# A change to a kernel

A Trainium2 kernel in raw Bass. Each change is traced through the code before it is run; then its result is given, and at the end why.

## The inputs

From the reference program:

~~~python
D_MODEL = 1024
BATCH = 1
SEQ = 256
DEPTH = 2
GDN_HEADS = 4
GDN_HEAD_DIM = 128
GDN_WIDTH = GDN_HEADS * GDN_HEAD_DIM
GDN_CONV = 4
GDN_CHUNK = 64
RWKV_HEADS = 8
RWKV_HEAD_DIM = 64
RWKV_WIDTH = RWKV_HEADS * RWKV_HEAD_DIM
RWKV_W_LORA = 64
RWKV_A_LORA = 64
RWKV_G_LORA = 128
RWKV_IN = 3 * RWKV_WIDTH + RWKV_W_LORA + RWKV_A_LORA + RWKV_G_LORA
SB_HEADS = 8
SB_HEAD_DIM = 64
SB_WIDTH = SB_HEADS * SB_HEAD_DIM
SB_BLOCK = 128
N_BRANCH = 3
IN_SPLITS = (3 * GDN_WIDTH, GDN_WIDTH, GDN_HEADS, GDN_HEADS, RWKV_IN, 3 * SB_WIDTH, N_BRANCH * D_MODEL)
D_IN = 3 * GDN_WIDTH + GDN_WIDTH + 2 * GDN_HEADS + RWKV_IN + 3 * SB_WIDTH + N_BRANCH * D_MODEL
D_FF_DENSE = 2816
N_EXPERTS = 8
TOP_K = 2
D_FF_EXPERT = 3584
N_DENSE_LAYERS = (DEPTH + 1) // 2
N_MOE_LAYERS = DEPTH // 2
RMS_EPS = 1e-6
GN_EPS = 64e-5
L2_EPS = 1e-6
kernel_name = "hybrid_gdn_rwkv7_stickbreak_moe"
~~~

The reference program's inputs, by name, type and shape:

~~~text
x: float32 [1, 256, 1024]
norm_mix_g: float32 [2, 1024]
w_in: float32 [2, 1024, 8456]
gdn_conv_w: float32 [2, 4, 1536]
gdn_a_log: float32 [2, 4]
gdn_dt_bias: float32 [2, 4]
gdn_norm_g: float32 [2, 128]
rwkv_mu: float32 [2, 1792]
rwkv_w0: float32 [2, 512]
rwkv_w2: float32 [2, 64, 512]
rwkv_a0: float32 [2, 512]
rwkv_a2: float32 [2, 64, 512]
rwkv_g2: float32 [2, 128, 512]
rwkv_k_k: float32 [2, 512]
rwkv_k_a: float32 [2, 512]
rwkv_r_k: float32 [2, 8, 64]
rwkv_ln_g: float32 [2, 512]
rwkv_ln_b: float32 [2, 512]
w_branch_gdn: float32 [2, 512, 1024]
w_branch_rwkv: float32 [2, 512, 1024]
w_branch_sb: float32 [2, 512, 1024]
w_out: float32 [2, 1024, 1024]
norm_ffn_g: float32 [2, 1024]
ffn_w_gate: float32 [1, 1024, 2816]
ffn_w_up: float32 [1, 1024, 2816]
ffn_w_down: float32 [1, 2816, 1024]
router_w: float32 [1, 1024, 8]
moe_w_gate: float32 [1, 8, 1024, 3584]
moe_w_up: float32 [1, 8, 1024, 3584]
moe_w_down: float32 [1, 8, 3584, 1024]
final_norm_g: float32 [1024]
~~~

## The kernel

This version passes the check below. Parts that the changes do not touch are left out, as marked.

~~~python
import math
from contextlib import ExitStack
import concourse.bass as bass
from concourse import mybir
F32 = mybir.dt.float32
I32 = mybir.dt.int32
ALU = mybir.AluOpType
ACT = mybir.ActivationFunctionType
AX_X = mybir.AxisListType.X
P = 128
D = 1024
KD = D // P
T = 256
NT = T // P
# ... lines 15 to 22 left out
FFD, FFE, NE = 2816, 3584, 8
# ... lines 24 to 27 left out
CAP = 80
MAX_PASSES = 2 * T // CAP + NE
MIN_PASSES = -(-2 * T // CAP)
# ... lines 31 to 47 left out
    def by(self, ins, n=1):
# ... lines 49 to 54 left out
def build(nc, a, out):
    ctx = ExitStack()
    with ctx:
# ... lines 58 to 66 left out
        x = sb("x", [P, NT, D])
        hn = sb("hn", [P, NT, D])
        hnT = sb("hnT", [P, KD, T])
        oT = sb("oT", [P, 3, GH, T])
        ident = sb("ident", [P, P])
# ... lines 72 to 75 left out
        before = sb("before", [P, P])
# ... lines 77 to 85 left out
        slots_iota = sb("slots_iota", [P, CAP])
# ... lines 87 to 95 left out
        stat = sb("stat", [P, 64])
# ... lines 97 to 110 left out
        def down_slot(n):
            lo = 2 * KH * HSLOT
            return pool[:, lo + 2 * n * D:lo + min(2 * n + (3 if n == 2 else 2), FB) * D].rearrange("p (f n) -> p f n", n=D)
        assert 2 * KH * HSLOT + FB * D <= MRING * SLOT
        banks = [ctx.enter_context(nc.psum_tensor(f"bank{i}", [P, 512], F32)) for i in range(8)]
        proj, B = banks[:2], banks[2:]
# ... lines 117 to 155 left out
        Av = region(512).rearrange("p (t j n) -> p t j n", t=NT, j=2)
        RU = region(512).rearrange("p (t j n) -> p t j n", t=NT, j=2)
        RC = region(512).rearrange("p (t j n) -> p t j n", t=NT, j=2)
        WcT = region(512).rearrange("p (b t j n) -> p b t j n", b=2, t=NT, j=2)
        Z = region(NCH * 256).rearrange("p (c j n) -> p c j n", c=NCH, j=2)
        Ec = region(16).rearrange("p (t j n) -> p t j n", t=NT, j=2)
        Dc = region(8).rearrange("p (j n) -> p j n", j=2)
        sv = region(1024).rearrange("p (t n) -> p t n", t=NT)
        sv_end = top[0]
        assert sv_end + 1024 <= hl_at
        KR = hn[:, 0, :].rearrange("p (t j k n) -> p t j k n", t=NT, j=2, k=2)
        BK = hn[:, 1, :].rearrange("p (t j k n) -> p t j k n", t=NT, j=2, k=2)
        y_tok = oT[:, 2].rearrange("p h t -> p (h t)").rearrange("p (t n) -> p t n", t=NT)
        top[0] = shared
        absz = region(1536).rearrange("p (b n) -> p b n", b=4)
        sp = region(1536).rearrange("p (b n) -> p b n", b=4)
        att = region(1536).rearrange("p (b n) -> p b n", b=4)
        top[0] = max(top[0], 2 * KH * HSLOT + FB * D)
        open_gate = region(OPEN * 2 * T).rearrange("p (m s t) -> p m s t", m=OPEN, s=2)
        mT_at = top[0]
        mT = region(KD * T).rearrange("p (j t) -> p j t", j=KD)
        gate = region(1024).rearrange("p (b n) -> p b n", b=2)
        mtmp = region(1024, sv_end).rearrange("p (b n) -> p b n", b=2)
        top[0] = MRING * SLOT
# ... lines 180 to 185 stand in the diff
        sel = region(NT * CAP).rearrange("p (t n) -> p t n", t=NT)
        selw = region(NT * CAP).rearrange("p (t n) -> p t n", t=NT)
        selwT = region(T)
        ye = hnT[:, 0:4, :].rearrange("p k t -> p (k t)")
        fgain = hnT[:, 4:8, :].rearrange("p k t -> p (k t)")
        rt = region(NT * 16 * NE).rearrange("p (t k e) -> p t k e", t=NT, k=16)
        rs = region(64)
        table = region(32)
        selb = region(NT * CAP).rearrange("p (t n) -> p t n", t=NT)
        pass_expert = sb("pass_expert", [1, 32], I32)
        upto = region(NE * NE).rearrange("p (e f) -> p e f", e=NE)
        steps_of = region(max(NE * NE, 16 * NE))
        vec_loaded = [sem(f"vec{l}_loaded") for l in range(DEPTH)]
        par_loaded = sem("par_loaded")
        x_loaded = [sem(f"x{t}_loaded") for t in range(NT)]
        fgain_loaded = sem("fgain_loaded")
        ident_ready = sem("ident_ready")
        consts_ready = sem("consts_ready")
        pool_step = sem("pool_step")
        vec_mm = sem("vec_mm")
        vec_ready = sem("vec_ready")
        slot_loaded = [sem(f"slot{i}_loaded") for i in range(MRING)]
        hid_loaded, dwn_loaded = slot_loaded[0:2 * KH], slot_loaded[2 * KH:2 * KH + 3]
        hid_used = sem("hidden_used")
        dwn_used = sem("down_used")
        out_stored = sem("out_stored")
# ... lines 212 to 226 left out
        for l in range(DEPTH):
# ... lines 228 to 245 left out
            if l == 0:
# ... lines 247 to 249 left out
                for f in range(0, FFD, SW):
                    it["ffn"].append((
                        add_load(tiled(a["ffn_w_gate"][0])[:, :, f:f + SW], (KD, SW), FFN_SLOTS),
                        add_load(tiled(a["ffn_w_up"][0])[:, :, f:f + SW], (KD, SW), FFN_SLOTS),
                        add_load(tiled(a["ffn_w_down"][0][f:f + SW, :]), (SW // P, D), FFN_SLOTS)))
# ... lines 255 to 360 left out
        xo_mm = sig("xo_mm", 4)
        xo_ready = sig("xo_ready", 4)
        ff_mm = sig("ff_mm", 22)
        ff_silu = sig("ff_silu", 22)
        ff_ready = sig("ff_ready", 22)
        down_mm = sig("down_mm", 12)
        fx_ready = sig("fx_ready", 2)
        once = [ff_mm, ff_silu, ff_ready, down_mm, fx_ready]
        logit_mm = sem("logit_mm")
        oneh_ready = sem("oneh_ready")
        rank_mm = sem("rank_mm")
        passes_ready = sem("passes_ready")
        sel_ready = sem("sel_ready")
        gather_mm = sem("gather_mm")
        xg_ready = sem("xg_ready")
        selT_mm = sem("selT_mm")
        selT_ready = sem("selT_ready")
        he_silu, he_ready, hid_mm, dwn_mm = ff_silu.handle, ff_ready.handle, proj_mm.handle, down_mm.handle
        ye_ready = sem("ye_ready")
        sc_mm = sem("sc_mm")
        sc_added = sem("sc_added")
        fin_ready = sem("fin_ready")
        frms_ready = sem("frms_ready")
        margin_ready = sem("margin_ready")
# ... lines 385 to 390 stand in the diff
            return ap.rearrange("p (m h n) -> p m h n", h=2, n=1 << b)[:, :, h, :]
        def rep(ap, n):
            return ap.unsqueeze(1).to_broadcast([ap.shape[0], n, ap.shape[1]])
        gate_at = lambda m: 21 + m if m < OPEN else 21 + 2 * m
        branch_at = lambda m: 21 + OPEN + m if m < OPEN else 22 + 2 * m
        norm_bank = lambda t, q: (B[4], B[5], B[0], B[1])[2 * t + q]
        freed = {}
        hid_base = DEPTH * proj_mm.per_layer
        ff_base = ff_ready.per_layer
        down_base = down_mm.per_layer
        block = ctx.enter_context(nc.Block())
        @block.gpsimd
        def _(gp):
            steps = [0]
            def link(ins):
                steps[0] += 1
                ins.then_inc(pool_step, 1)
                gp.wait_ge(pool_step, steps[0])
            def keep(dst, src, pattern, base, mult, op, fill=0.0):
                link(gp.affine_select(out=dst, in_=src, pattern=pattern, compare_op=op, fill=fill, base=base,
                                      channel_multiplier=mult))
            for i, v in enumerate((RMS_EPS, L2_EPS, GN_EPS)):
                link(gp.memset(eps_c[:, i:i + 1], v))
            link(gp.memset(ones[:], 1.0))
            gp.affine_select(out=ident[:], in_=ones[:], pattern=[[-1, P]], compare_op=ALU.is_equal, fill=0.0, base=0,
# ... lines 416 to 428 left out
            folded(eye[:], ident)
# ... lines 430 to 459 left out
            link(gp.iota(slots_iota[:], pattern=[[1, CAP]], base=0, channel_multiplier=0,
# ... lines 461 to 498 left out
        def _(pe):
# ... lines 500 to 585 left out
            def transposes_of_hn(l, half, t):
                xnorm_ready.wait(pe, l, 2 * half + t + 1)
                for q in range(2):
                    for k in range(4):
                        ins = pe.transpose(norm_bank(t, q)[:, k * P:(k + 1) * P],
                                           hn[:, t, (4 * q + k) * P:(4 * q + k + 1) * P], ident[:])
# ... lines 592 to 628 left out
            def deltanet(l, steps):
# ... lines 630 to 650 left out
                g = stat[:, 0:8]
# ... lines 652 to 659 left out
                for kind in range(2):
                    for t in range(NT):
                        for h in range(GH):
                            ins = pe.transpose(B[4 * kind + t][:, h * P:(h + 1) * P],
                                               qkv[:, 4 + 4 * kind + h, t * P:(t + 1) * P], ident[:])
# ... lines 665 to 738 left out
                for t in range(NT):
                    on_ready.wait(pe, l, t + 1)
                    for h in range(GH):
                        ins = pe.transpose(B[2 + t][:, h * P:(h + 1) * P], on[:, t, h, :], ident[:])
                    onT_mm.by(ins)
            def rwkv(l, projections, steps, gates):
# ... lines 745 to 770 left out
                for q in range(2):
# ... lines 772 to 781 left out
                    for t in range(NT):
                        for k in range(2):
# ... lines 784 to 789 left out
                            for s in range(2):
                                for j in range(2):
                                    ins = pe.transpose(bank[:, (2 * s + j) * P:(2 * s + j + 1) * P], srcs[s](j), ident[:])
# ... lines 793 to 882 left out
                for t in range(NT):
                    for j in range(RP):
                        ins = pe.transpose(B[1 + t][:, j * P:(j + 1) * P], y_tok[:, t, j * P:(j + 1) * P], ident[:])
# ... lines 886 to 1021 left out
            def routing():
# ... lines 1023 to 1029 left out
                    if t == 0:
                        xo_ready.wait(pe, 1, 2)
                        transposes_of_hn(1, 1, 1)
                ins.then_inc(logit_mm, 1)
                pe.wait_ge(oneh_ready, 1)
                oh = [rt[:, t, 0, :] for t in range(NT)]
                mm(B[5][:, 0:NE], before[:], oh[0], start=True, stop=True)
                mm(B[5][:, NE:2 * NE], before[:], oh[1], start=True, stop=False)
                mm(B[5][:, NE:2 * NE], ones[:], oh[0], start=False, stop=True)
                mm(B[5][:, 2 * NE:3 * NE], ones[:], oh[0], start=True, stop=False)
                mm(B[5][:, 2 * NE:3 * NE], ones[:], oh[1], start=False, stop=True).then_inc(rank_mm, 1)
            def columns_mm(bank, cs, w, rhs, start, stop):
                for h in range(2):
                    rows = slice(64 * h, 64 * h + 64)
                    ins = mm(bank[rows, cs], w[:, rows], rhs, start=start, stop=stop, skip_group_check=True)
                return ins
            def gather(i):
                pe.wait_ge(sel_ready, i + 1)
                for k in range(KD):
                    cs = slice((k % 4) * CAP, (k % 4 + 1) * CAP)
                    for t in range(NT):
                        ins = columns_mm(B[k // 4], cs, hn[:, t, k * P:(k + 1) * P], sel[:, t, :],
                                         start=(t == 0), stop=(t == NT - 1))
                    if k % 4 == 3:
# ... lines 1054 to 1060 stand in the diff
                pe.wait_ge(xg_ready, 1)
                selection_rows(0)
                pe.wait_ge(passes_ready, 1)
                n_pass = pe.value_load(pass_expert[0:1, 0:1], min_val=MIN_PASSES, max_val=MAX_PASSES)
                groups = (range(0, SPLIT), range(SPLIT, FB))
                hidden_banks = ((B[2], B[3]), (proj[0], proj[1]))
                with pe.Fori(0, n_pass) as i:
                    pe.wait_ge(xg_ready, i * 2 + 2)
                    pe.wait_ge(selT_ready, i + 1)
                    for half in range(2):
                        mm(B[4 + half][0:CAP, :], zeros[:, 0:CAP], zeros[:, :], start=True, stop=False,
                           skip_group_check=True)
                    with pe.Fori(0, NR) as j:
                        def slot_tiles(n, g):
                            kk, s = n // 2, n % 2
                            for k in range(2):
                                for f in groups[g]:
                                    at = f - groups[g][0]
                                    ins = columns_mm(hidden_banks[g][s], slice(at * CAP, (at + 1) * CAP),
                                                     hidden_slot(n)[:, k, f * P:(f + 1) * P], xgT[:, 2 * kk + k, :],
                                                     start=(kk == 0 and k == 0 and at == 0),
                                                     stop=(kk == KH - 1 and k == 1))
                            return ins
                        def hidden_arrived(n):
                            pe.wait_ge(hid_loaded[n], i * (16 * NR) + j * 16 + 16 * (slot_count[n] + 1))
                        def hidden():
# ... lines 1087 to 1091 left out
                            pe.wait_ge(sc_added, i * 4 + 4)
# ... lines 1093 to 1098 left out
                            n = 2 * KH - 2
                            hidden_arrived(n)
                            slot_tiles(n, 0)
                            hidden_arrived(n + 1)
                            slot_tiles(n + 1, 0).then_inc(hid_mm, 1)
                            slot_tiles(n, 1).then_inc(hid_used, 1)
                            slot_tiles(n + 1, 1).then_inc(hid_used, 1)
                        def down(g):
                            pe.wait_ge(he_ready, i * (2 * NR) + j * 2 + (ff_base + g + 3))
                            for f in groups[g]:
                                n, at = min(f // 2, 2), f - 2 * min(f // 2, 2)
                                if at == 0:
                                    pe.wait_ge(dwn_loaded[n],
                                               i * (16 * NR) + j * 16 + 16 * (slot_count[2 * KH + n] + 1))
                            for half in range(2):
                                for f in groups[g]:
                                    n, at = min(f // 2, 2), f - 2 * min(f // 2, 2)
                                    ins = mm(B[4 + half][0:CAP, :], heT[:, f, :],
                                             down_slot(n)[:, at, half * 512:half * 512 + 512], start=False, stop=False,
                                             skip_group_check=True)
                                if g == 1:
                                    ins.then_inc(dwn_mm, 1)
                                elif half == 1:
                                    ins.then_inc(dwn_used, 1)
# ... lines 1123 to 1131 stand in the diff
                                pe.wait_ge(ye_ready, i * 2 + (max(half, t) + 1))
# ... lines 1133 to 1140 stand in the diff
            pe.wait_ge(ident_ready, 1)
            for l in range(DEPTH):
                first_projections(l)
                rw_steps, sb_steps, gate_steps = rwkv_projections(l), sb_projections(l), gate_projections(l)
                deltanet(l, rw_steps)
                rwkv(l, rw_steps, sb_steps, gate_steps)
                attention(l, gate_steps)
                merge(l, gate_steps)
                if l == 0:
                    dense_ffn(l)
                else:
                    routing()
                    experts()
        @block.scalar
        def _(act):
            steps = [0]
            def link(ins):
                steps[0] += 1
                ins.then_inc(act_step, 1)
                act.wait_ge(act_step, steps[0])
            A = act.activation
            def ln_exp_tables():
                act.preload_act_table_set("natural_log_exp_and_others")
            def rms(l, half):
                ln_exp_tables()
                for t in range(NT):
# ... lines 1167 to 1172 left out
                    ins = A(hn[:, t, :], x[:, t, :], ACT.Square, accum_out=stat[:, 32 + t:33 + t])
                    link(ins)
                    link(A(stat[:, 34 + t:35 + t], stat[:, 32 + t:33 + t], ACT.Ln, scale=1.0 / D, bias=eps_c[:, 0:1]))
                    rms_ready.by(A(stat[:, 36 + t:37 + t], stat[:, 34 + t:35 + t], ACT.Exp, scale=-0.5))
            def stage_steps(l, first, n, i0):
                for i in range(n):
# ... lines 1179 to 1181 left out
                    raw_ready.by(A(stage[:, (i0 + i) % 2, :, 4:260],
                                   proj_view(l, first + i), ACT.Copy))
                    yield
            def sb_steps(l):
                for i in range(4):
                    proj_mm.wait(act, l, 15 + i + 1)
                    qk_ready.by(A(qkT[:, 2 * i:2 * i + 2, :], proj_view(l, 15 + i), ACT.Copy,
                                  scale=0.125 if i < 2 else 1.0))
                    yield
                for t in range(NT):
                    proj_mm.wait(act, l, 19 + t + 1)
                    sv_ready.by(A(sv[:, t, :], proj[(l * proj_mm.per_layer + 19 + t) % 2][:, :], ACT.Copy))
# ... lines 1194 to 1199 left out
            def solver(l, run):
                for g in range(2):
                    x0_mm.wait(act, l, 2 * run + g + 1)
                    x0_ready.by(A(XX[:, g, 0], B[2 + g][:, 0:T].rearrange("p (i n) -> p i n", i=4), ACT.Copy))
                for b in range(1, 6):
                    for g in range(2):
                        n = 10 * run + 2 * (b - 1) + g
                        y_mm.wait(act, l, n + 1)
                        y_ready.by(A(Y[:, 4 * g:4 * g + 4, :], B[g][:, 0:T].rearrange("p (i n) -> p i n", i=4), ACT.Copy))
            def deltanet(l, raws):
# ... lines 1210 to 1217 left out
                square_ready.by(A(square[:, :, :], qkv[:, 0:8, :], ACT.Square))
# ... lines 1219 to 1221 left out
                A(stat[:, 60:64], head_scalars[:, l, 0, :], ACT.Exp)
                ba_abs.wait(act, l, 1)
                link(A(sc[:, 16:32], sc[:, 16:32], ACT.Exp, scale=-1.0))
# ... lines 1225 to 1243 left out
                for t in range(NT):
# ... lines 1245 to 1247 left out
                    uw_ready.by(A(U[:, t], B[t][:, :].rearrange("p (h n) -> p h n", h=GH), ACT.Copy))
                for t in range(NT):
                    uw_mm.wait(act, l, 2 + t + 1)
                    uw_ready.by(A(wT[:, t], B[2 + t][:, :].rearrange("p (t h n) -> p t h n", t=NT, h=GH), ACT.Copy,
                                  scale=-1.0))
                for t in range(NT):
                    o_mm.wait(act, l, t + 1)
                    osq_ready.by(A(on[:, t], B[t][:, :].rearrange("p (h n) -> p h n", h=GH), ACT.Square))
# ... lines 1256 to 1258 left out
                    link(A(stat[:, 44 + 4 * t:48 + 4 * t], stat[:, 44 + 4 * t:48 + 4 * t], ACT.Ln, scale=1.0 / P,
                           bias=eps_c[:, 0:1]))
                    ors_ready.by(A(stat[:, 44 + 4 * t:48 + 4 * t], stat[:, 44 + 4 * t:48 + 4 * t], ACT.Exp, scale=-0.5))
            def rwkv(l, raws, sbs):
# ... lines 1263 to 1284 left out
                krs_ready.by(A(rsq[:, :, :], rsq[:, :, :], ACT.Exp, scale=-0.5))
                all_of(raws)
                for q in range(2):
                    for t in range(NT):
                        for j in range(2):
# ... lines 1290 to 1295 left out
                            A(E[:, t, j, 2, :], bank[:, 0:P], ACT.Exp, scale=-1.0)
# ... lines 1297 to 1300 left out
                    for t in range(NT):
                        for k in range(2):
                            bank = (B[4], B[5], B[0], B[1])[2 * t + k]
                            tk_mm.wait(act, l, 4 * q + 2 * t + k + 1)
                            if k == 0:
                                A(TK[:, t, 0, :], bank[:, 0:T], ACT.Copy)
                                tk_ready.by(A(TK[:, t, 1, :], bank[:, T:2 * T], ACT.Copy, scale=-1.0))
                            else:
                                tk_ready.by(A(TK[:, t, 2:4, :], bank[:, :].rearrange("p (k n) -> p k n", k=2), ACT.Copy))
# ... lines 1310 to 1312 left out
                    av_ready.by(A(Av[:, :, :, :], B[0][:, :].rearrange("p (t j n) -> p t j n", t=NT, j=2), ACT.Copy))
                    rw_mm.wait(act, l, 2 * q + 1)
                    for b in range(2):
                        rw_ready.by(A(WcT[:, b], B[2 + b][:, 0:T].rearrange("p (t j n) -> p t j n", t=NT, j=2), ACT.Copy))
                    rw_mm.wait(act, l, 2 * q + 2)
                    rw_ready.by(A(RU[:, :, :, :], B[1][:, :].rearrange("p (t j n) -> p t j n", t=NT, j=2), ACT.Copy))
                    for t in range(NT):
                        ry_mm.wait(act, l, 2 * q + t + 1)
                        ry_ready.by(A(y_tok[:, t, q * T:(q + 1) * T], (B[5], B[0])[t][:, 0:T], ACT.Copy))
# ... lines 1322 to 1324 left out
                ysq_ready.by(A(ysq[:, :, :], y_tok[:, :, :], ACT.Square))
                yvar_ready.wait(act, l, 1)
                link(A(sc[:, 160:176], sc[:, 160:176], ACT.Ln, scale=1.0 / 64, bias=eps_c[:, 2:3]))
                yrs_ready.by(A(sc[:, 160:176], sc[:, 160:176], ACT.Exp, scale=-0.5))
            def attention(l):
                ob_ready.wait(act, l, 2)
                def log1p(h):
# ... lines 1332 to 1335 left out
                    link(A(absz[:, h % 4, :], absz[:, h % 4, :], ACT.Exp, scale=-1.0))
# ... lines 1337 to 1340 left out
                for j in range(4):
# ... lines 1342 to 1350 left out
                    oc_ready.by(A(oT[:, 2, j, :], B[4 + j % 2][:, 0:T], ACT.Copy))
# ... lines 1352 to 1366 left out
            for l in range(DEPTH):
                rms(l, 0)
                act.wait_ge(vec_ready, l + 1)
                raws, sbs = stage_steps(l, 8, 7, 6), sb_steps(l)
                deltanet(l, raws)
                rwkv(l, raws, sbs)
                attention(l)
                merge(l)
                rms(l, 1)
                if l == 0:
                    dense_ffn(l)
            act.wait_ge(margin_ready, 1)
            A(rs[:, 8:10], rs[:, 4:6], ACT.Exp).then_inc(marg_exp, 1)
            act.wait_ge(passes_ready, 1)
            n_pass = act.value_load(pass_expert[0:1, 0:1], min_val=MIN_PASSES, max_val=MAX_PASSES)
            with act.Fori(0, n_pass) as i:
                for r in range(NR):
                    act.wait_ge(hid_mm, i * NR + (hid_base + r + 1))
                    A(sge[:, 0:SPLIT, :], B[2][:, 0:SPLIT * CAP].rearrange("p (f n) -> p f n", f=SPLIT),
                      ACT.Silu).then_inc(he_silu, 1)
                    act.wait_ge(hid_used, i * (2 * KH * NR) + (2 * KH * (r + 1)))
                    A(sge[:, SPLIT:FB, :], proj[0][:, 0:(FB - SPLIT) * CAP].rearrange("p (f n) -> p f n", f=FB - SPLIT),
                      ACT.Silu).then_inc(he_silu, 1)
                for half in range(2):
# ... lines 1391 to 1402 stand in the diff
            def link(ins):
                steps[0] += 1
                ins.then_inc(dve_step, 1)
                v.wait_ge(dve_step, steps[0])
            tt, ts, stt = v.tensor_tensor, v.tensor_scalar, v.scalar_tensor_tensor
            heads = lambda bank: bank.rearrange("p (h n) -> p h n", h=4)
            def vec(l, row, n=1):
                return vecs[:, l, row:row + n]
            def scaled(l, half, t):
                rms_ready.wait(v, l, 2 * half + t + 1)
                xnorm_ready.by(ts(hn[:, t, :], x[:, t, :], stat[:, 36 + t:37 + t], None, ALU.mult))
            def turned(l, half, t):
                for q in range(2):
                    hnT_mm.wait(v, l, 4 * half + 2 * t + q + 1)
                    hnT_ready.by(tt(hnT[:, 4 * q:4 * q + 4, t * P:(t + 1) * P], heads(norm_bank(t, q)[:, :]),
                                    over(vec(l, (V_NMG, V_NFG)[half] + 4 * q, 4), P), ALU.mult))
            def lerp_steps(l):
                for at, i in enumerate(RW_ORDER):
                    raw_ready.wait(v, l, 6 + at + 1)
                    b = (6 + at) % 2
                    link(tt(hl[:, 2 * i:2 * i + 2, :], stage[:, b, :, 3:259], stage[:, b, :, 4:260], ALU.subtract))
                    for s in range(2):
                        ins = stt(hl[:, 2 * i + s, :], hl[:, 2 * i + s, :], vec(l, V_MU + 2 * i + s),
                                  stage[:, b, s, 4:260], ALU.mult, ALU.add)
# ... lines 1427 to 1451 left out
            def deltanet(l, lerps):
                link(v.memset(stage[:, :, :, 0:4], 0.0))
                for i in range(6):
                    raw_ready.wait(v, l, i + 1)
                    for tap in range(4):
                        for s in range(2):
# ... lines 1458 to 1460 left out
                            if tap == 0:
                                ins = ts(qkv[:, j, :], src, w, None, ALU.mult)
                            else:
                                ins = stt(qkv[:, j, :], src, w, qkv[:, j, :], ALU.mult, ALU.add)
# ... lines 1465 to 1474 left out
                link(ts(w[:, 1], ba[:, :, 0:4], -1.0, None, ALU.mult))
                ba_abs.by(stt(sc[:, 16:32], sc[:, 0:16], -1.0, sc[:, 0:16], ALU.mult, ALU.max))
                ba_ln.wait(v, l, 1)
                link(stt(sc[:, 32:48], sc[:, 0:16], 0.0, sc[:, 16:32], ALU.max, ALU.add))
                sp3 = sc[:, 32:48].rearrange("p (k t h) -> p k t h", k=2, t=NT)
                g_ready.by(stt(stat[:, 0:8].rearrange("p (t h) -> p t h", t=NT), sp3[:, 0], -1.0,
                               rep(stat[:, 60:64], NT), ALU.mult, ALU.mult))
# ... lines 1482 to 1487 left out
                stt(th(88), lnk, -0.5, G, ALU.mult, ALU.add)
                stt(th(80), lnq, -0.5, G, ALU.mult, ALU.add)
                stt(th(96), lnk, -0.5, G, ALU.mult, ALU.subtract)
                link(ts(th(112), sp3[:, 1], -1.0, None, ALU.mult))
                tt(th(88), th(88), th(112), ALU.add)
                ts(th(80), th(80), -0.5 * math.log(P), None, ALU.add)
                link(tt(th(104), th(96), Gt, ALU.add))
                scal_ready.by(v.memset(stat[:, 63:64], 0.0))
# ... lines 1496 to 1515 left out
                for c in range(NCH):
# ... lines 1517 to 1522 left out
                    if c < NCH - 1:
# ... lines 1524 to 1526 left out
                        for h in range(GH if c else 0):
                            ins = stt(S[:, h, :], S[:, h, :], sc[:, 64 + 4 * c + h:65 + 4 * c + h],
                                      B[5][:, h * P:(h + 1) * P], ALU.mult, ALU.add)
                        s_ready.by(ins)
                for t in range(NT):
                    osq_ready.wait(v, l, t + 1)
                    oss_ready.by(v.tensor_reduce(stat[:, 44 + 4 * t:48 + 4 * t], on[:, t], AX_X, ALU.add))
                    ors_ready.wait(v, l, t + 1)
                    on_ready.by(tt(on[:, t], heads(B[t][:, :]), over(stat[:, 44 + 4 * t:48 + 4 * t], P), ALU.mult))
                next(lerps)
                for t in range(NT):
                    onT_mm.wait(v, l, t + 1)
                    zt_ready.wait(v, l, 2)
                    oa_ready.by(stt(oT[:, 0, :, t * P:(t + 1) * P], heads(B[2 + t][:, :]), vec(l, V_GNG),
                                    zT[:, :, t * P:(t + 1) * P], ALU.mult, ALU.mult))
            def rwkv(l, lerps):
# ... lines 1543 to 1553 left out
                link(stt(rtmp2[:, :, :], aT[:, :, :], -1.0, over(vec(l, V_KA, 4), T), ALU.add, ALU.mult))
                tt(rtmp[:, :, :], r, over(vec(l, V_RK, 4), T), ALU.mult)
                link(stt(k, rtmp2[:, :, :], 1.0, k, ALU.add, ALU.mult))
# ... lines 1557 to 1613 left out
                link(ts(sc[:, 144:160], sc[:, 144:160], 1.0 / 64, None, ALU.mult))
# ... lines 1615 to 1620 left out
                for t in range(NT):
                    ynT_mm.wait(v, l, t + 1)
                    for j in range(RP):
                        ins = ts(rtmp[:, j, t * P:(t + 1) * P], B[1 + t][:, j * P:(j + 1) * P], vec(l, V_LNG + j),
# ... lines 1625 to 1631 left out
            def attention(l):
                opens = ((0,), (1,), (2,), (3,))
                for j in range(4):
                    for h in (2 * j, 2 * j + 1):
# ... lines 1636 to 1638 left out
                        sp_raw.by(stt(sp[:, h % 4, :], B[h % 4][:, 0:384], 0.0, absz[:, h % 4, :], ALU.max, ALU.add))
# ... lines 1640 to 1684 left out
            def routing():
                V = lambda k: rt[:, :, k, :]
                col = lambda k: rs[:, 2 * k:2 * k + 2]
                for t in range(NT):
                    link(ts(rt[:, t, 9, :], slots_iota[:, 0:NE], -1.0, float(NE), ALU.mult, ALU.add))
                square = [P, NE, NE]
                link(tt(upto, over(slots_iota[:, 0:NE], NE), rep(slots_iota[:, 0:NE], NE), ALU.is_ge))
                marks = -(-T // CAP)
                link(ts(table[:, 0:marks], slots_iota[:, 0:marks], float(CAP), 0.5, ALU.mult, ALU.add))
# ... lines 1694 to 1702 left out
                link(stt(V(4), V(3), NEG, V(1), ALU.mult, ALU.add))
                first_of_greatest(V(4), col(1), V(5))
                tt(col(2), col(1), col(0), ALU.subtract).then_inc(margin_ready, 1)
                tt(V(0), V(3), V(5), ALU.add).then_inc(oneh_ready, 1)
                v.wait_ge(marg_exp, 1)
                link(ts(col(5), col(4), 1.0, None, ALU.add))
# ... lines 1709 to 1715 left out
                link(ts(rt[:, 0, 6, 0:1], rt[:, 0, 6, 0:1], 1.0, None, ALU.max))
# ... lines 1717 to 1720 left out
                for t in range(NT):
                    link(stt(rt[:, t, 10, :], rt[:, 0, 8, :], float(CAP), B[5][:, NE * t:NE * t + NE], ALU.mult, ALU.add))
# ... lines 1723 to 1725 left out
            def pass_table():
                ended = steps_of[0:1, 0:MAX_PASSES * NE].rearrange("p (i e) -> p i e", i=MAX_PASSES)
                link(tt(ended, over(slots_iota[0:1, 0:MAX_PASSES], NE), rep(rt[0:1, 0, 7, :], MAX_PASSES), ALU.is_ge))
                link(v.tensor_reduce(table[0:1, 1:MAX_PASSES + 1], ended, AX_X, ALU.add))
                link(v.tensor_copy(table[0:1, 0:1], rt[0:1, 0, 7, NE - 1:NE]))
                link(ts(table[0:1, 1:MAX_PASSES + 1], table[0:1, 1:MAX_PASSES + 1], float(NE - 1), None, ALU.min))
                link(ts(table[0:1, MAX_PASSES + 1:MAX_PASSES + 2], table[0:1, 0:1], -1.0, None, ALU.add))
                v.tensor_copy(pass_expert[0:1, 0:MAX_PASSES + 2], table[0:1, 0:MAX_PASSES + 2]).then_inc(passes_ready, 1)
                v.wait_ge(passes_ready, 1)
            def places(i):
                for t in range(NT):
                    p1, p2 = rs[:, 16 + t:17 + t], rs[:, 18 + t:19 + t]
                    w1, w2 = rs[:, 12 + t:13 + t], rs[:, 14 + t:15 + t]
                    ts(sel[:, t, :], slots_iota[:], p1, None, ALU.is_equal)
                    ts(selw[:, t, :], slots_iota[:], p1, w1, ALU.is_equal, ALU.mult)
                    ts(selb[:, t, :], slots_iota[:], p2, w2, ALU.is_equal, ALU.mult).then_inc(seld, 1)
                    v.wait_ge(seld, i * 4 + (2 * t + 1))
                    stt(sel[:, t, :], slots_iota[:], p2, sel[:, t, :], ALU.is_equal, ALU.add)
                    ins = tt(selw[:, t, :], selw[:, t, :], selb[:, t, :], ALU.add)
                    if t == 0:
                        ins.then_inc(seld, 1)
                ins.then_inc(sel_ready, 1)
                v.wait_ge(sel_ready, i + 1)
                ts(rs[:, 16:20], rs[:, 16:20], -float(CAP), None, ALU.add).then_inc(seld, 1)
                v.wait_ge(seld, i * 4 + 4)
            def gathered(i):
                for q in range(2):
                    v.wait_ge(gather_mm, i * 2 + (q + 1))
                    tt(xgT[:, 4 * q:4 * q + 4, :], B[q][:, 0:4 * CAP].rearrange("p (k n) -> p k n", k=4),
# ... lines 1755 to 1770 stand in the diff
                           B[3][:, 0:SPLIT * CAP].rearrange("p (f n) -> p f n", f=SPLIT), ALU.mult).then_inc(he_ready, 1)
                        v.wait_ge(he_silu, i * (2 * NR) + (ff_base + 2 * r + 2))
                        tt(heT[:, SPLIT:FB, :], sge[:, SPLIT:FB, :],
                           proj[1][:, 0:(FB - SPLIT) * CAP].rearrange("p (f n) -> p f n", f=FB - SPLIT),
# ... lines 1775 to 1788 stand in the diff
                v.tensor_copy(vecs[:, l, 0:V_ROWS], proj[1][:, 0:V_ROWS]).then_inc(vec_ready, 1)
                v.wait_ge(vec_ready, l + 1)
                turned(l, 0, 0)
                scaled(l, 0, 1)
                turned(l, 0, 1)
                lerps = lerp_steps(l)
                deltanet(l, lerps)
                rwkv(l, lerps)
                attention(l)
                merge(l)
                if l == 0:
# ... lines 1800 to 1810 stand in the diff
                sp_.dma_start(x[:, t, :], a["x"][0, t * P:(t + 1) * P, :]).then_inc(x_loaded[t], 16)
            def vectors(l):
                for name, row, n in (("norm_mix_g", V_NMG, 8), ("norm_ffn_g", V_NFG, 8), ("rwkv_mu", V_MU, 14),
                                     ("rwkv_a0", V_A0, 4), ("rwkv_k_k", V_KK, 4), ("rwkv_k_a", V_KA, 4),
                                     ("rwkv_ln_g", V_LNG, 4), ("rwkv_ln_b", V_LNB, 4), ("gdn_norm_g", V_GNG, 1)):
                    sp_.dma_start(vec_rows[row:row + n, l, :],
                                  a[name][l].rearrange("(r n) -> r n", n=P)).then_inc(vec_loaded[l], 16)
                sp_.dma_start(vec_rows[V_RK:V_RK + 4, l, :],
                              a["rwkv_r_k"][l].rearrange("(r h) n -> r (h n)", h=2)).then_inc(vec_loaded[l], 16)
                sp_.dma_start(vec_rows[V_CONV:V_CONV + 48, l, :],
                              a["gdn_conv_w"][l].rearrange("i (r n) -> (i r) n", n=P)).then_inc(vec_loaded[l], 16)
            def load(n):
                src, _, s, _, former = loads[n]
                if former is not None:
                    sp_.wait_ge(*freed[former])
                if n == L[0]["ffn_first"]:
                    merge_step.wait(sp_, 0, 12)
                if n >= L[0]["ffn_first"] and former is None and (s + 1) * SLOT > mT_at:
                    xo_mm.wait(sp_, 0, 4)
                sp_.dma_start(weights(n), src).then_inc(slot_loaded[s], 16)
            load(0)
            vectors(0)
            for n in range(1, RING):
                load(n)
            vectors(1)
            for l in range(DEPTH):
                sp_.dma_start(lora[0:64, l, :], a["rwkv_w2"][l]).then_inc(par_loaded, 16)
                sp_.dma_start(lora[64:128, l, :], a["rwkv_a2"][l]).then_inc(par_loaded, 16)
                sp_.dma_start(g2[:, l, :], a["rwkv_g2"][l]).then_inc(par_loaded, 16)
                sp_.dma_start(w0[:, l, :], a["rwkv_w0"][l].partition_broadcast(P)).then_inc(par_loaded, 16)
                sp_.dma_start(head_scalars[:, l, 0, :], a["gdn_a_log"][l].partition_broadcast(P)).then_inc(par_loaded, 16)
                sp_.dma_start(head_scalars[:, l, 1, :], a["gdn_dt_bias"][l].partition_broadcast(P)).then_inc(par_loaded, 16)
            sp_.dma_start(router_w[:], a["router_w"][0].rearrange("(k p) n -> p k n", p=P)).then_inc(par_loaded, 16)
            for n in range(RING, n_loads):
                load(n)
            def hidden_load(n, e, col):
# ... lines 1847 to 1849 left out
                sp_.dma_start(hidden_slot(n), src).then_inc(hid_loaded[n], 16)
            def down_load(n, e, rows):
                src = a["moe_w_down"][0, e, rows, :].rearrange("a (f p) n -> p (a f) n", p=P)
                sp_.dma_start(down_slot(n), src).then_inc(dwn_loaded[n], 16)
            def down_rows(n):
                return 2 * n * P, (3 if n == 2 else 2) * P
            oc_ready.wait(sp_, DEPTH - 1, 4)
            for n in range(RING, MRING):
                if slot_last[n] is not None:
                    sp_.wait_ge(*freed[slot_last[n]])
# ... lines 1860 to 1863 left out
            for ring in [None] + sorted(range(RING), key=lambda n: slot_last[n]):
                if ring is not None:
                    sp_.wait_ge(*freed[slot_last[ring]])
# ... lines 1867 to 1871 left out
                        fetched.append(n)
            assert len(fetched) == 2 * KH
            sp_.wait_ge(passes_ready, 1)
            sp_.dma_start(fgain, a["final_norm_g"].partition_broadcast(P)).then_inc(fgain_loaded, 16)
            def later_round(e, col, hid, dwn):
                for n in range(2 * KH):
                    sp_.wait_ge(hid_used, hid + (n + 1))
                    hidden_load(n, bass.ds(e, 1), bass.ds(col, FB * P))
                for n in range(3):
                    if n < 2:
                        sp_.wait_ge(dwn_used, dwn + 1)
                    else:
                        sp_.wait_ge(dwn_mm, dwn * 2 + (down_base + 2))
                    lo, size = down_rows(n)
                    down_load(n, bass.ds(e, 1), bass.ds(col + lo, size))
            def rest_of_pass(i, e):
                with sp_.Fori(0, NR - 1) as j:
                    later_round(e, j * (FB * P) + FB * P, i * (2 * KH * NR) + j * (2 * KH), i * NR + j)
            more = sp_.value_load(pass_expert[0:1, MAX_PASSES + 1:MAX_PASSES + 2], min_val=MIN_PASSES - 1,
                                  max_val=MAX_PASSES - 1)
            with sp_.Fori(0, more) as i:
                e = sp_.value_load(pass_expert[0:1, bass.ds(i + 1, 1)], min_val=0, max_val=NE - 1)
                rest_of_pass(i, e)
                e = sp_.value_load(pass_expert[0:1, bass.ds(i + 2, 1)], min_val=0, max_val=NE - 1)
# ... lines 1896 to 1905 stand in the diff
_INS = ['x', 'norm_mix_g', 'w_in', 'gdn_conv_w', 'gdn_a_log', 'gdn_dt_bias', 'gdn_norm_g', 'rwkv_mu', 'rwkv_w0',
        'rwkv_w2', 'rwkv_a0', 'rwkv_a2', 'rwkv_g2', 'rwkv_k_k', 'rwkv_k_a', 'rwkv_r_k', 'rwkv_ln_g', 'rwkv_ln_b',
        'w_branch_gdn', 'w_branch_rwkv', 'w_branch_sb', 'w_out', 'norm_ffn_g', 'ffn_w_gate', 'ffn_w_up', 'ffn_w_down',
        'router_w', 'moe_w_gate', 'moe_w_up', 'moe_w_down', 'final_norm_g']
def kernel(**inputs):
    import numpy as _np
    import concourse.bacc as _bacc
    from concourse import mybir as _mybir
    from concourse.bass_utils import run_bass_kernel_spmd as _run
    nc = _bacc.Bacc("TRN2", target_bir_lowering=False, num_devices=1)
    arrays, args = {}, {}
    for name in _INS:
        arr = _np.ascontiguousarray(inputs[name])
        arrays[f"in_{name}_dram"] = arr
        args[name] = nc.dram_tensor(f"in_{name}_dram", arr.shape, _mybir.dt.from_np(arr.dtype), kind="ExternalInput").ap()
    out = nc.dram_tensor("out_0_dram", (1, T, D), F32, kind="ExternalOutput").ap()
    build(nc, args, out)
    r = _run(nc, [arrays], core_ids=[0])
    return r.results[0]["out_0_dram"]
~~~

## The check

Each version is built for the chip and then run in the instruction-level simulator with its race detector on. The run must end, and the outputs must be finite and agree with the reference within bounds. A version can fail by a data race, a semaphore race, a deadlock, NaN or inf, wrong values, a read of memory that it has not written, or a refusal by the build. The simulator fills memory that was never written with NaN and refuses most reads of bytes that still belong to an earlier tile.

## Change 1, to the kernel above

~~~diff
--- before.py
+++ after.py
@@ -180,6 +180,8 @@
         ffT = region(22 * T).rearrange("p (j t) -> p j t", j=22)
         sg = region(512).rearrange("p (b n) -> p b n", b=2)
         top[0] = MRING * SLOT
+        xf = pool[:, 0:NT * D].rearrange("p (t n) -> p t n", t=NT)
+        xs = pool[:, NT * D:2 * NT * D].rearrange("p (t n) -> p t n", t=NT)
         xgT = region(KD * CAP).rearrange("p (k n) -> p k n", k=KD)
         heT = region(FB * CAP).rearrange("p (j n) -> p j n", j=FB)
         sge = region(FB * CAP).rearrange("p (j n) -> p j n", j=FB)
@@ -385,6 +387,7 @@
         seld = sem("sel_parts_ready")
         all_added = sem("all_added")
         marg_exp = sem("marg_exp")
+        fin0_ready, xf_ready = marg_exp, oneh_ready
         def over(ap, n):
             return ap.unsqueeze(2).to_broadcast([ap.shape[0], ap.shape[1], n])
         def side(ap, b, h):
@@ -1054,7 +1057,7 @@
                         ins.then_inc(gather_mm, 1)
             def selection_rows(i):
                 for t in range(NT):
-                    ins = pe.transpose(B[0][0:CAP, t * P:(t + 1) * P], selw[:, t, :], ident[:])
+                    ins = pe.transpose(B[2][0:CAP, t * P:(t + 1) * P], selw[:, t, :], ident[:])
                 ins.then_inc(selT_mm, 1)
             def experts():
                 gather(0)
@@ -1123,9 +1126,6 @@
                         hidden()
                         down(0)
                         down(1)
-                    pe.wait_ge(sc_added, i * 4 + 4)
-                    gather(i + 1)
-                    pe.wait_ge(xg_ready, i * 2 + 4)
                     for half in range(2):
                         for t in range(NT):
                             if half or t == 0:
@@ -1133,8 +1133,9 @@
                             ins = mm((B[0], B[1], proj[0], proj[1])[t + 2 * half][:, :], selwT[0:CAP, t * P:(t + 1) * P],
                                      ye[0:CAP, half * 512:half * 512 + 512], start=True, stop=True)
                             ins.then_inc(sc_mm, 1)
-                    pe.wait_ge(sc_added, i * 4 + 5)
                     selection_rows(i + 1)
+                    pe.wait_ge(sc_added, i * 4 + 6)
+                    gather(i + 1)
             def vectors(l):
                 pe.wait_ge(vec_loaded[l], 16 * 11)
                 pe.transpose(proj[1][:, 0:V_ROWS], vec_rows[0:V_ROWS, l, :], ident[0:V_ROWS, 0:V_ROWS]).then_inc(vec_mm, 1)
@@ -1391,12 +1392,15 @@
                     act.wait_ge(dwn_mm, i * (2 * NR) + (down_base + 2 * NR - 1 + half))
                     A(ye[0:CAP, half * 512:half * 512 + 512], B[4 + half][0:CAP, :], ACT.Copy).then_inc(ye_ready, 1)
             ln_exp_tables()
-            act.wait_ge(all_added, 1)
             for t in range(NT):
-                ins = A(hn[:, t, :], x[:, t, :], ACT.Square, accum_out=stat[:, 32 + t:33 + t])
+                act.wait_ge(all_added, t + 1)
+                ins = A(xs[:, t, :], x[:, t, :], ACT.Square, accum_out=stat[:, 32 + t:33 + t])
             link(ins)
             link(A(stat[:, 34:36], stat[:, 32:34], ACT.Ln, scale=1.0 / D, bias=eps_c[:, 0:1]))
             A(stat[:, 36:38], stat[:, 34:36], ACT.Exp, scale=-0.5).then_inc(frms_ready, 1)
+            act.wait_ge(frms_ready, 1)
+            act.wait_ge(xf_ready, 2)
+            A(xf[:, 0, :], xf[:, 0, :], ACT.Copy, scale=stat[:, 36:37]).then_inc(fin0_ready, 1)
         @block.vector
         def _(v):
             steps = [0]
@@ -1755,16 +1759,17 @@
                        over(vec(1, V_NFG + 4 * q, 4), CAP), ALU.mult).then_inc(xg_ready, 1)
             def selection_rows(i):
                 v.wait_ge(selT_mm, i + 1)
-                v.tensor_copy(selwT[0:CAP, :], B[0][0:CAP, 0:T]).then_inc(selT_ready, 1)
+                v.tensor_copy(selwT[0:CAP, :], B[2][0:CAP, 0:T]).then_inc(selT_ready, 1)
             def experts():
                 v.memset(rs[:, 61:62], 0.0).then_inc(sc_added, 4)
                 v.memset(rs[:, 62:63], 0.0).then_inc(he_ready, 2)
                 places(0)
                 pass_table()
-                n_pass = v.value_load(pass_expert[0:1, 0:1], min_val=MIN_PASSES, max_val=MAX_PASSES)
+                more = v.value_load(pass_expert[0:1, MAX_PASSES + 1:MAX_PASSES + 2], min_val=MIN_PASSES - 1,
+                                    max_val=MAX_PASSES - 1)
                 gathered(0)
                 selection_rows(0)
-                with v.Fori(0, n_pass) as i:
+                def one_pass(i, last):
                     for r in range(NR):
                         v.wait_ge(he_silu, i * (2 * NR) + (ff_base + 2 * r + 1))
                         tt(heT[:, 0:SPLIT, :], sge[:, 0:SPLIT, :],
@@ -1775,14 +1780,18 @@
                            ALU.mult).then_inc(he_ready, 1)
                         if r == 1:
                             places(i + 1)
-                    gathered(i + 1)
                     for half in range(2):
                         for t in range(NT):
                             v.wait_ge(sc_mm, i * 4 + (2 * half + t + 1))
                             cs = slice(half * 512, half * 512 + 512)
                             ins = tt(x[:, t, cs], x[:, t, cs], (B[0], B[1], proj[0], proj[1])[t + 2 * half][:, :], ALU.add)
-                            ins.then_inc(sc_added, 1)
-                    selection_rows(i + 1)
+                            ins.then_inc(all_added if last and half else sc_added, 1)
+                    if not last:
+                        selection_rows(i + 1)
+                        gathered(i + 1)
+                with v.Fori(0, more) as i:
+                    one_pass(i, False)
+                one_pass(more, True)
             for l in range(DEPTH):
                 scaled(l, 0, 0)
                 v.wait_ge(vec_mm, l + 1)
@@ -1800,11 +1809,14 @@
                     dense_ffn(l)
             routing()
             experts()
-            v.memset(rs[:, 60:61], 0.0).then_inc(all_added, 1)
-            v.wait_ge(frms_ready, 1)
             v.wait_ge(fgain_loaded, 16)
             for t in range(NT):
-                stt(x[:, t, :], x[:, t, :], stat[:, 36 + t:37 + t], fgain, ALU.mult, ALU.mult).then_inc(fin_ready, 1)
+                v.wait_ge(all_added, t + 1)
+                ins = tt(xf[:, t, :], x[:, t, :], fgain, ALU.mult)
+            ins.then_inc(xf_ready, 1)
+            v.wait_ge(xf_ready, 2)
+            v.wait_ge(frms_ready, 1)
+            ts(xf[:, 1, :], xf[:, 1, :], stat[:, 37:38], None, ALU.mult).then_inc(fin_ready, 1)
         @block.sync
         def _(sp_):
             for t in range(NT):
@@ -1896,10 +1908,9 @@
                 later_round(e, 0, i * (2 * KH * NR) + (2 * KH * (NR - 1)), i * NR + (NR - 1))
             e = sp_.value_load(pass_expert[0:1, bass.ds(more + 1, 1)], min_val=0, max_val=NE - 1)
             rest_of_pass(more, e)
-            sp_.wait_ge(fin_ready, 1)
-            sp_.dma_start(out[0, 0:P, :], x[:, 0, :]).then_inc(out_stored, 16)
-            sp_.wait_ge(fin_ready, 2)
-            sp_.dma_start(out[0, P:T, :], x[:, 1, :]).then_inc(out_stored, 16)
+            for t in range(NT):
+                sp_.wait_ge(*((fin0_ready, 2), (fin_ready, 1))[t])
+                sp_.dma_start(out[0, t * P:(t + 1) * P, :], xf[:, t, :]).then_inc(out_stored, 16)
             sp_.wait_ge(out_stored, 32)
         for name, s in signals:
             assert s.given == s.per_layer * (1 if s in once else DEPTH), (name, s.given, s.per_layer)
~~~

### Trace

1. The hunks in order.
 - `xf` is `pool[:, 0:2048]` and `xs` is `pool[:, 2048:4096]`, each viewed as [P, 2, 1024].
 - `fin0_ready` aliases `marg_exp`; `xf_ready` aliases `oneh_ready`.
 - PE `selection_rows` writes B[2] instead of B[0].
 - PE pass tail: `gather(i + 1)` and its `sc_added`/`xg_ready` waits leave the place before the scatter. Order is now scatter, `selection_rows(i + 1)`, wait `sc_added >= 4i+6`, `gather(i + 1)`.
 - ACT tail: Square goes to `xs` behind `all_added >= t+1`, and a scaled Copy on `xf[:, 0]` is added.
 - Vector: copy from B[2]; loop over `more` passes plus a peeled last one; `gathered` moves to the end; the last two adds increment `all_added`.
 - Vector tail: gain product into `xf`, then a scale of `xf[:, 1]`.
 - SP stores `xf` behind `marg_exp >= 2` and `fin_ready >= 1`.

2. Sizes and trip counts. D=1024 and NT=2, so `xf` and `xs` use 4096 columns of `pool`, inside the weight slots. `MIN_PASSES` is ceil(512/80)=7, `MAX_PASSES` is 6+8=14. The table holds passes in column 0, passes-1 in column 15 (`MAX_PASSES + 1`), and 16 entries are copied. `more` is therefore n_pass-1, and Vector loads it after `v.wait_ge(passes_ready, 1)`. With n_pass=7, the loop runs i=0..5 and the peeled call i=6. ACT and PE run 7 trips. The counts match.

3. Does `selection_rows(i + 1)` on PE read `selw` before it is written? Formerly `gather(i + 1)` ran first and supplied `sel_ready >= i+2`; that wait now comes later. The down slots hold 2, 2 and 3 blocks, so FB=7 and NR=3584/(7*128)=4. `places(i + 1)` runs at r==1 and contains `v.wait_ge(sel_ready, i + 1)`, with argument i+1 hence value i+2, before Vector goes on to r=2 and r=3. PE's last `down(1)` waits `he_ready` at 8i+2*3+ff_base+4. Counting the initial 2, that is the second increment of round 3, issued after the `sel_ready` wait. PE reaches the transposes only behind it. The order holds transitively.

4. B[2] occupancy. Transposes write [80, 256] into B[2] at the end of pass i. Its last reader is ACT's Silu of round 3. Vector's `heT` product waits `he_silu` for that Silu, and PE's `down(0)` waits the resulting `he_ready`. So the Silu is finished. Next, pass i+1's hidden matmuls overwrite B[2]; the top of that trip waits `selT_ready >= i+2`, given by the Vector copy out of B[2]. The hidden group's first matmul has `start=True` on both 64-row halves, clearing the bits the transposes set; the Trainium skill's PSUM page gives the region as bank by quadrants written. For the first use, `selection_rows(0)` follows `sel_ready` and `xg_ready`, after Vector's routing; the merge lines that last read B[2] are left out, but Vector's norm and routing consume the merged x. The last trip's transposes have no reader and harm none.

5. B[0] and B[1]. Scatter at pass i writes them. Was `gathered(i)` finished reading? The top of the trip waits `xg_ready >= 2i+2`, both halves. After the scatter, `gather(i + 1)` overwrites B[0], B[1]. Values of `sc_added`: 4 at start; pass 0 half 0 gives 6. The wait is 6, so both adds from those banks are done. Pass 3: 12+4+2=18, the wait is 18. Last pass, i=6: start 28, half 0 reaches 30, the wait is 30, and half 1 goes to `all_added`. It is met exactly, without a hang.

6. proj banks. The half-1 adds may still read them when PE starts pass i+1. The hidden code carries `pe.wait_ge(sc_added, i * 4 + 4)`, for pass 1 the value 8: all four adds of pass 0. Its neighbours are left out, but the old tail let PE leave a pass with only 5 of 8, so this wait already protected proj. At the scatter, `proj[0]` and `proj[1]` were consumed by Silu and the `heT` product before `he_ready`.

7. Can the new order deadlock? PE: scatter, transposes, wait for two adds, gather. Vector: four adds gated by four `sc_mm`, then `selT_mm >= i+2`, then `gather_mm`. PE posts `sc_mm` and `selT_mm` without needing Vector beyond earlier work; the two half-0 adds release the gather; then `xg_ready` releases the next trip. On the last pass Vector skips both reads and PE needs neither `selT_ready` nor `xg_ready` afterwards. No cycle.

8. Reused data. `selwT` is rewritten after Vector saw all four `sc_mm`, so PE's reads are over. `xgT` likewise. `sel` is rewritten at r==1 of a pass, after `gathered(i)` had waited for the gather that read it. ACT rewrites `ye` behind the next pass's `dwn_mm`, later on PE than the scatter; MATMULs complete in program order by the skill's TensorE page.

9. Is `xf`/`xs` memory still in use? SP fills hidden slots for every round, and PE waits each `hid_loaded` before reading. The last `all_added` increments follow the last `sc_mm`, which is later on PE than every hidden and down read. So no weight DMA or matmul remains on these bytes. Meanwhile the extra `gather(7)` still reads `hn` and `sel`; Square now writes `xs`, not `hn`, so the removed ordering is not needed. xs and xf are disjoint.

10. Reads of `x`. ACT t=0 waits `all_added >= 1`, from the half-1 t=0 add. The half-0 add of the same row incremented only `sc_added`. Is it covered? It is earlier on Vector's strict FIFO, with two instructions and `sc_mm` waits after it; `places` in the same way covers three writes by one `seld`. Vector's own read is behind the same wait. Value 2 covers row 1.

11. Aliased semaphores. `oneh_ready`: 1 in routing, 2 after the second `xf` product; PE's wait for 1 precedes all experts work, which Vector follows. `marg_exp`: 1 from ACT, Vector waits 1 in routing; ACT's second increment is after `all_added`. Each has one incrementing engine, ordered after the old wait.

12. Tail operands. `xf[:, 0]` is written by Vector, ACT waits `xf_ready >= 2`, and row 0's product precedes the incrementing one. `stat[:, 36:37]` is behind `frms_ready`. A [P,1] scale is legal for ACTIVATE by the skill's ScalarE page. Vector waits `xf_ready >= 2` and `frms_ready` before scaling row 1. `fgain` is [P, 1024] and `fgain_loaded` is awaited. Each row gets x*gain*rstd once, and SP waits for the matching writer; SP's total of 32 matches two stores.

13. No fault was found. The riskiest access is the early transpose of `selw`, closed by `he_ready` of round 3, which follows the `sel_ready` wait inside `places`. Next is the last pass's `sc_added` value of 30, exactly met. What remains is the left-out lines and the builder's view of the Copy with a pointer scale. The forecast is a pass.

Verdict before the run: it passes the check (chance of passing: 86 in 100).

### Result

The version passed the check. It also gave the right result on a Trainium2 chip.

## Why change 1 passed

A near version deadlocked:

~~~text
DeadlockException: Deadlock detected!
simulate(): machine quiescent with 9 timeline(s) still parked — deadlock:
  The program has branches, so an instruction said to be still to come may never run.
  Core 0: PE is stuck at I-6123 (Matmult, kernel.py:1060): xg_ready (Sem243) is 16 and must be >= 17. Everything found on this core that adds to it has run; DVE I-8517 (TensorTensor, kernel.py:1759) is the last in program order.
  Core 0: ACT is stuck at I-9263 (EventSemaphore, just after kernel.py:1404): barrier_Pool_Activation_PE_DVE_SP_release (Sem97) is 0 and must be >= 1. PL I-9272 (EventSemaphore) would add 4, but comes 1 instruction after I-9271, where PL is stuck.
[cut]
~~~

From that version to this one:

~~~diff
--- before.py
+++ after.py
@@ -1058,5 +1058,5 @@
             def selection_rows(i):
                 for t in range(NT):
-                    ins = pe.transpose(B[0][0:CAP, t * P:(t + 1) * P], selw[:, t, :], ident[:])
+                    ins = pe.transpose(B[2][0:CAP, t * P:(t + 1) * P], selw[:, t, :], ident[:])
                 ins.then_inc(selT_mm, 1)
             def experts():
@@ -1134,8 +1134,7 @@
                                      ye[0:CAP, half * 512:half * 512 + 512], start=True, stop=True)
                             ins.then_inc(sc_mm, 1)
+                    selection_rows(i + 1)
                     pe.wait_ge(sc_added, i * 4 + 6)
                     gather(i + 1)
-                    pe.wait_ge(xg_ready, i * 2 + 3)
-                    selection_rows(i + 1)
             def vectors(l):
                 pe.wait_ge(vec_loaded[l], 16 * 11)
@@ -1761,5 +1760,5 @@
             def selection_rows(i):
                 v.wait_ge(selT_mm, i + 1)
-                v.tensor_copy(selwT[0:CAP, :], B[0][0:CAP, 0:T]).then_inc(selT_ready, 1)
+                v.tensor_copy(selwT[0:CAP, :], B[2][0:CAP, 0:T]).then_inc(selT_ready, 1)
             def experts():
                 v.memset(rs[:, 61:62], 0.0).then_inc(sc_added, 4)
@@ -1789,6 +1788,6 @@
                             ins.then_inc(all_added if last and half else sc_added, 1)
                     if not last:
+                        selection_rows(i + 1)
                         gathered(i + 1)
-                        selection_rows(i + 1)
                 with v.Fori(0, more) as i:
                     one_pass(i, False)
~~~

The risky place is the last pass. Vector now peels it with `one_pass(more, True)` and skips `gathered(i + 1)`, while PE's loop still runs its whole tail every trip.

The near version had `pe.wait_ge(xg_ready, i * 2 + 3)` before `selection_rows(i + 1)`, since those transposes overwrote B[0], which `gathered` reads. The message has PE at the transpose with `xg_ready` "is 16 and must be >= 17". Solving 2i+3 = 17 gives i = 7, the last of 8 passes. `gathered(0)` plus 7 looped calls give 8 × 2 = 16, and no further increment exists. The rule comes from code and message: each wait on the consumer's last trip whose value exceeds what the calls before the loop and the earlier trips gave together needs an increment from that last trip.

The passing version transposes into B[2] before the gather, so that wait is unnecessary. The printed tail waits only on `ye_ready`, on `sel_ready` inside `gather(i + 1)`, which the peeled pass still gives through `places(i + 1)`, and on `sc_added` at 4i+6, for i = 7 the value 34: 4 initial, 28 from seven passes, 2 from the last half 0. B[2]'s old contents are consumed before the `he_ready` wait in `down(0)`. Its next use waits `selT_ready`. The earlier kernel ran `gathered(i + 1)` on every trip, which met PE's `xg_ready` waits.

The trace in hindsight. The forecast was right. Step 7 decided it: on the last pass "PE needs neither `selT_ready` nor `xg_ready` afterwards". Steps 3 and 4 close the memory side of the move to B[2].

One slip, step 9: "The last `all_added` increments follow the last `sc_mm`". The first of the two follows only the third `sc_mm`. The conclusion stands, since all weight reads precede the first `sc_mm` on PE. Step 6 also infers too much from the old tail's 5 of 8: in both versions the `selT_ready` wait at the top of the next trip is met only by a Vector copy issued after all four adds, so the printed code already protects the proj banks.

The run took 8 passes by the near version's message; at i = 7 the same formulas hold. Steps 4 and 6 rested partly on left-out lines, for B[2]'s earlier use and the neighbours of `pe.wait_ge(sc_added, i * 4 + 4)`. The result settles for this input those doubts and the builder's acceptance of the pointer scale. Other pass counts: not run.

To carry over. When a producer's loop has its last trip peeled and a step dropped there, evaluate every wait of the consumer's unpeeled loop at its last index, and check that a bank move replaces the order a removed wait gave.
